# Distribution of the first-half output projections between the two mLSTM head groups

A Trainium2 kernel in Tile, reviewed for correctness before it was run.

## The reference

~~~python
import math
import jax, jax.numpy as jnp
from jax import lax
import numpy as np
D_MODEL = 1024
BATCH = 1
SEQ = 1024
DEPTH = 1
D_MIX = D_MODEL
ATTN_HEADS = 8
ATTN_HEAD_DIM = 64
ATTN_WIDTH = ATTN_HEADS * ATTN_HEAD_DIM
MLSTM_HEADS = 4
MLSTM_HEAD_DIM = 128
MLSTM_WIDTH = MLSTM_HEADS * MLSTM_HEAD_DIM
DILATED_PATTERNS = ((128, 1), (512, 4), (2048, 16))
ATTN_BLOCK = 128
ROPE_THETA = 500000.0
ROPE_DIM = ATTN_HEAD_DIM // 4
CONV_WIDTH = 4
MLSTM_CHUNK = 64
D_FF = 4 * D_MODEL
PLE_DIM = 256
RMS_EPS = 1e-6
IN_PROJ_WIDTH = 3 * ATTN_WIDTH + 4 * MLSTM_WIDTH + 2 * MLSTM_HEADS
kernel_name = "hymba_dilated_attn_mlstm_block"
def rms_norm(x, g):
    xf = x.astype(jnp.float32)
    y = xf * lax.rsqrt(jnp.mean(xf * xf, axis=-1, keepdims=True) + RMS_EPS)
    return (y * g.astype(jnp.float32)).astype(x.dtype)
def partial_rope(x, pos):
    half = ROPE_DIM // 2
    inv_freq = jnp.power(ROPE_THETA, -jnp.arange(half, dtype=jnp.float32) / half)
    ang = pos.astype(jnp.float32)[:, None] * inv_freq[None, :]
    cos, sin = jnp.cos(ang), jnp.sin(ang)
    xr = x[..., :ROPE_DIM].astype(jnp.float32)
    x1, x2 = xr[..., :half], xr[..., half:]
    rot = jnp.concatenate([x1 * cos - x2 * sin, x2 * cos + x1 * sin], axis=-1)
    return jnp.concatenate([rot.astype(x.dtype), x[..., ROPE_DIM:]], axis=-1)
def dilated_window_partial(q, k, v, window, dilation):
    B, H, S, hd = q.shape
    n_back = window // dilation
    L = S // dilation
    nb = -(-L // ATTN_BLOCK)
    Lp = nb * ATTN_BLOCK
    blk = ATTN_BLOCK
    def to_sub(t):
        t = t.reshape(B, H, L, dilation, hd).transpose(0, 1, 3, 2, 4)
        t = jnp.pad(t, ((0, 0), (0, 0), (0, 0), (0, Lp - L), (0, 0)))
        return t.reshape(B, H, dilation, nb, blk, hd)
    def with_prev(t):
        prev = jnp.pad(t, ((0, 0), (0, 0), (0, 0), (1, 0), (0, 0), (0, 0)))[:, :, :, :-1]
        return jnp.concatenate([prev, t], axis=4)
    qs = to_sub(q)
    kb = with_prev(to_sub(k))
    vb = with_prev(to_sub(v))
    s = jnp.einsum('bhrnqd,bhrnkd->bhrnqk', qs, kb) * (1.0 / math.sqrt(hd))
    qi = jnp.arange(blk)[:, None]
    ki = jnp.arange(2 * blk)[None, :]
    dist = qi + blk - ki
    key_pos = jnp.arange(nb)[:, None, None] * blk + ki[None] - blk
    valid = (dist >= 0) & (dist <= n_back) & (key_pos >= 0)
    s = jnp.where(valid, s, -jnp.inf)
    m = jnp.max(s, axis=-1)
    pexp = jnp.exp(s - m[..., None])
    den = jnp.sum(pexp, axis=-1)
    num = jnp.einsum('bhrnqk,bhrnkd->bhrnqd', pexp, vb)
    def back_vec(t):
        t = t.reshape(B, H, dilation, Lp, hd)[:, :, :, :L]
        return t.transpose(0, 1, 3, 2, 4).reshape(B, H, S, hd)
    def back_scalar(t):
        t = t.reshape(B, H, dilation, Lp)[:, :, :, :L]
        return t.transpose(0, 1, 3, 2).reshape(B, H, S)
    return back_vec(num), back_scalar(m), back_scalar(den)
def dilated_attention(q, k, v):
    parts = [dilated_window_partial(q, k, v, w, d) for (w, d) in DILATED_PATTERNS]
    m_all = jnp.max(jnp.stack([pm for (_, pm, _) in parts]), axis=0)
    num = sum(pn * jnp.exp(pm - m_all)[..., None] for (pn, pm, _) in parts)
    den = sum(pd * jnp.exp(pm - m_all) for (_, pm, pd) in parts)
    return num / den[..., None]
def mlstm_chunkwise(q, k, v, i_pre, f_pre):
    B, H, S, dh = q.shape
    Lc = MLSTM_CHUNK
    nc = S // Lc
    k = k * (1.0 / math.sqrt(dh))
    logf = jax.nn.log_sigmoid(f_pre)
    def chunks(t):
        t = t.reshape(B, H, nc, Lc, *t.shape[3:])
        return jnp.moveaxis(t, 2, 0)
    xs = (chunks(q), chunks(k), chunks(v), chunks(i_pre), chunks(logf))
    causal = jnp.tril(jnp.ones((Lc, Lc), dtype=bool))
    def step(carry, inp):
        C, n, m = carry
        qc, kc, vc, ic, fc = inp
        b = jnp.cumsum(fc, axis=-1)
        log_d = b[..., :, None] - b[..., None, :] + ic[..., None, :]
        log_d = jnp.where(causal, log_d, -jnp.inf)
        log_inter = b + m[..., None]
        m_t = jnp.maximum(log_inter, jnp.max(log_d, axis=-1))
        w_intra = jnp.exp(log_d - m_t[..., None])
        w_inter = jnp.exp(log_inter - m_t)
        qk = jnp.einsum('bhtd,bhsd->bhts', qc, kc) * w_intra
        num = (w_inter[..., None] * jnp.einsum('bhtd,bhde->bhte', qc, C)
               + jnp.einsum('bhts,bhse->bhte', qk, vc))
        den = w_inter * jnp.einsum('bhtd,bhd->bht', qc, n) + jnp.sum(qk, axis=-1)
        h = num / jnp.maximum(jnp.abs(den), jnp.exp(-m_t))[..., None]
        b_last = b[..., -1]
        log_s = b_last[..., None] - b + ic
        m_new = jnp.maximum(b_last + m, jnp.max(log_s, axis=-1))
        decay = jnp.exp(b_last + m - m_new)
        ws = jnp.exp(log_s - m_new[..., None])
        C_new = decay[..., None, None] * C + jnp.einsum('bhs,bhsd,bhse->bhde', ws, kc, vc)
        n_new = decay[..., None] * n + jnp.einsum('bhs,bhsd->bhd', ws, kc)
        return (C_new, n_new, m_new), h
    init = (jnp.zeros((B, H, dh, dh), jnp.float32),
            jnp.zeros((B, H, dh), jnp.float32),
            jnp.zeros((B, H), jnp.float32))
    _, hs = lax.scan(step, init, xs)
    return jnp.moveaxis(hs, 0, 2).reshape(B, H, S, dh)
def causal_short_conv(x, w, b):
    S = x.shape[1]
    xp = jnp.pad(x, ((0, 0), (CONV_WIDTH - 1, 0), (0, 0)))
    return sum(w[j] * xp[:, j:j + S] for j in range(CONV_WIDTH)) + b
def split_heads(t, n_heads, hd):
    B, S, _ = t.shape
    return t.reshape(B, S, n_heads, hd).transpose(0, 2, 1, 3)
def merge_heads(t):
    B, H, S, hd = t.shape
    return t.transpose(0, 2, 1, 3).reshape(B, S, H * hd)
def setup_inputs(seed: int = 0) -> dict:
    key = jax.random.key(seed)
    ks = jax.random.split(key, 20)
    f32 = jnp.float32
    def nrm(k, shape, scale):
        return jax.random.normal(k, shape, f32) * scale
    x = jax.random.normal(ks[0], (BATCH, SEQ, D_MODEL), f32)
    p = jax.random.normal(ks[1], (DEPTH, BATCH, SEQ, PLE_DIM), f32)
    norm_mix_g = 1.0 + nrm(ks[2], (DEPTH, D_MODEL), 0.02)
    w_in = nrm(ks[3], (DEPTH, D_MODEL, IN_PROJ_WIDTH), D_MODEL ** -0.5)
    conv_w = nrm(ks[4], (DEPTH, CONV_WIDTH, 2 * MLSTM_WIDTH), CONV_WIDTH ** -0.5)
    conv_b = nrm(ks[5], (DEPTH, 2 * MLSTM_WIDTH), 0.01)
    i_bias = nrm(ks[6], (DEPTH, MLSTM_HEADS), 0.1)
    f_bias = (jnp.linspace(3.0, 6.0, MLSTM_HEADS, dtype=f32)[None, :]
              + nrm(ks[7], (DEPTH, MLSTM_HEADS), 0.1))
    gate_b = jnp.concatenate([i_bias, f_bias], axis=-1)
    mlstm_norm_g = 1.0 + nrm(ks[8], (DEPTH, MLSTM_WIDTH), 0.02)
    w_out = nrm(ks[9], (DEPTH, D_MIX, D_MODEL), D_MIX ** -0.5)
    norm_mlp_g = 1.0 + nrm(ks[10], (DEPTH, D_MODEL), 0.02)
    w_up = nrm(ks[11], (DEPTH, D_MODEL, D_FF), D_MODEL ** -0.5)
    w_down = nrm(ks[12], (DEPTH, D_FF, D_MODEL), D_FF ** -0.5)
    norm_ple_g = 1.0 + nrm(ks[13], (DEPTH, D_MODEL), 0.02)
    w_ple_gate = nrm(ks[14], (DEPTH, D_MODEL, D_MODEL), D_MODEL ** -0.5)
    w_ple = nrm(ks[15], (DEPTH, PLE_DIM, D_MODEL), PLE_DIM ** -0.5)
    final_norm_g = 1.0 + nrm(ks[16], (D_MODEL,), 0.02)
    return {"x": x, "p": p, "norm_mix_g": norm_mix_g, "w_in": w_in,
            "conv_w": conv_w, "conv_b": conv_b, "gate_b": gate_b,
            "mlstm_norm_g": mlstm_norm_g, "w_out": w_out, "norm_mlp_g": norm_mlp_g,
            "w_up": w_up, "w_down": w_down, "norm_ple_g": norm_ple_g,
            "w_ple_gate": w_ple_gate, "w_ple": w_ple, "final_norm_g": final_norm_g}
def reference(x, p, norm_mix_g, w_in, conv_w, conv_b, gate_b, mlstm_norm_g, w_out,
              norm_mlp_g, w_up, w_down, norm_ple_g, w_ple_gate, w_ple, final_norm_g):
    B, S, _ = x.shape
    pos = jnp.arange(S, dtype=jnp.int32)
    A, M = ATTN_WIDTH, MLSTM_WIDTH
    h = x
    for layer in range(DEPTH):
        u = rms_norm(h, norm_mix_g[layer])
        proj = u @ w_in[layer]
        aq = proj[..., 0:A]
        ak = proj[..., A:2 * A]
        av = proj[..., 2 * A:3 * A]
        o0 = 3 * A
        mqk = proj[..., o0:o0 + 2 * M]
        mv = proj[..., o0 + 2 * M:o0 + 3 * M]
        mo = proj[..., o0 + 3 * M:o0 + 4 * M]
        gates = (proj[..., o0 + 4 * M:] + gate_b[layer]).astype(jnp.float32)
        qa = partial_rope(split_heads(aq, ATTN_HEADS, ATTN_HEAD_DIM), pos).astype(jnp.float32)
        ka = partial_rope(split_heads(ak, ATTN_HEADS, ATTN_HEAD_DIM), pos).astype(jnp.float32)
        va = split_heads(av, ATTN_HEADS, ATTN_HEAD_DIM).astype(jnp.float32)
        attn_out = merge_heads(dilated_attention(qa, ka, va)).astype(h.dtype)
        qk_c = jax.nn.silu(causal_short_conv(mqk, conv_w[layer], conv_b[layer]))
        qm = split_heads(qk_c[..., :M], MLSTM_HEADS, MLSTM_HEAD_DIM).astype(jnp.float32)
        km = split_heads(qk_c[..., M:], MLSTM_HEADS, MLSTM_HEAD_DIM).astype(jnp.float32)
        vm = split_heads(mv, MLSTM_HEADS, MLSTM_HEAD_DIM).astype(jnp.float32)
        i_pre = gates[..., :MLSTM_HEADS].transpose(0, 2, 1)
        f_pre = gates[..., MLSTM_HEADS:].transpose(0, 2, 1)
        hm = mlstm_chunkwise(qm, km, vm, i_pre, f_pre)
        hm = hm * lax.rsqrt(jnp.mean(hm * hm, axis=-1, keepdims=True) + RMS_EPS)
        hm = hm * mlstm_norm_g[layer].astype(jnp.float32).reshape(MLSTM_HEADS, 1, MLSTM_HEAD_DIM)
        mlstm_out = (jax.nn.sigmoid(mo.astype(jnp.float32)) * merge_heads(hm)).astype(h.dtype)
        mix = jnp.concatenate([attn_out, mlstm_out], axis=-1)
        h = h + mix @ w_out[layer]
        u = rms_norm(h, norm_mlp_g[layer])
        h = h + jnp.square(jax.nn.relu(u @ w_up[layer])) @ w_down[layer]
        gate = jax.nn.sigmoid(rms_norm(h, norm_ple_g[layer]) @ w_ple_gate[layer])
        h = h + gate * (p[layer] @ w_ple[layer])
    return rms_norm(h, final_norm_g)
_first_inputs = setup_inputs
def setup_inputs(seed=0):
    import zlib
    import numpy as np
    out = dict(_first_inputs(seed))
    spreads = {}
    factors = {'norm_mix_g': 4.22,
     'conv_b': 8.0,
     'mlstm_norm_g': 7.916,
     'norm_mlp_g': 3.517,
     'norm_ple_g': 8.0,
     'final_norm_g': 2.862}
    for name, (base, spread) in spreads.items():
        noise = np.random.default_rng([zlib.crc32(name.encode()), seed]).standard_normal(out[name].shape)
        drawn = base * np.exp(spread * noise) if base else spread * noise
        out[name] = __import__('jax').numpy.asarray(drawn.astype(out[name].dtype))
    for name, factor in factors.items():
        out[name] = (out[name] * factor).astype(out[name].dtype)
    return out
_drawn_inputs = setup_inputs
def setup_inputs(seed=0):
    import zlib
    import numpy as np
    out = dict(_drawn_inputs(seed))
    spreads = {}
    factors = {'conv_b': 8.0,
     'mlstm_norm_g': 9.291,
     'norm_ple_g': 200.0,
     'final_norm_g': 23.245,
     'norm_mlp_g': 3.235,
     'p': 8.0,
     'w_ple_gate': 8.0,
     'w_ple': 8.0}
    for name, (base, spread) in spreads.items():
        noise = np.random.default_rng([zlib.crc32(name.encode()), seed]).standard_normal(out[name].shape)
        drawn = base * np.exp(spread * noise) if base else spread * noise
        out[name] = __import__('jax').numpy.asarray(drawn.astype(out[name].dtype))
    for name, factor in factors.items():
        out[name] = (out[name] * factor).astype(out[name].dtype)
    return out
~~~

## The kernel before

This version deadlocked:

~~~text
DeadlockException: Deadlock detected!
Tile mv_5501 (needed by I-5505, InstTensorCopy from kernel.py::68) is waiting for a slot of tag 'op' of pool 'op' (bufs=14); all of that tag's slots are held by h_5327, h_5363, h_5399, h_5435, mk_5477, mk_5478, mk_5495, mk_5496, mq_5471, mq_5472, mq_5489, mq_5490, mv_5483, mv_5484.
Tile mph_5688 (needed by I-5690, InstTensorCopy from kernel.py::68) is waiting for a slot of tag 'mph' (without tag= or offset=, a tile's tag is its name) of pool 'cp' (bufs=3); all of that tag's slots are held by mph_5631, mph_5650, mph_5669.
Tile w_5781 (needed by I-5782, InstDMACopy from kernel.py::363) is waiting for a slot of tag 'w' (without tag= or offset=, a tile's tag is its name) of pool 'cp' (bufs=4); all of that tag's slots are held by w_5680, w_5733, w_5749, w_5765.
Tile wo_h_6240 (needed by I-6242, InstTensorCopy from kernel.py::62) is waiting for a slot of tag 'wh' of pool 'wp' (bufs=3); all of that tag's slots are held by wo_h_6115, wo_h_6151, wo_h_6187.
Tile wo_r_6317 (needed by I-6318, InstDMACopy from kernel.py::59) is waiting for a slot of tag 'wr' of pool 'wp' (bufs=2); all of that tag's slots are held by wo_r_6238, wo_r_6277.
Tile st_5812 (needed by I-5813, InstMatmult from kernel.py::75) is waiting for a slot of tag 'st' (without tag= or offset=, a tile's tag is its name) of pool 'psst' (bufs=2); all of that tag's slots are held by st_5777, st_5793.
[cut]
~~~

~~~python
import math
from contextlib import ExitStack
import numpy as np
import concourse.bass as bass
import concourse.tile as tile
from concourse import mybir
from concourse._compat import with_exitstack
F32 = mybir.dt.float32
F32R = mybir.dt.float32r
AF = mybir.ActivationFunctionType
ALU = mybir.AluOpType
PSUM = bass.MemoryType.PSUM
DRAM = bass.MemoryType.DRAM
P = 128
D = 1024
T = 1024
KT = D // P
CH = 512
NCH = T // CH
NB = T // P
AH, AHD = 8, 64
MH, MHD = 4, 128
FF = 4096
PLE = 256
EPS = 1e-6
THETA = 500000.0
PATTERNS = ((128, 1), (512, 4), (2048, 16))
LOW = -1.0e38
C_GMIX, C_GMLP, C_GPLE, C_GFIN = 0, 8, 16, 24
C_CW = 32
C_CB = 64
C_MG = 72
C_GB = 76
NCOL = 80
@with_exitstack
def layer_kernel(ctx, tc, xT, wqk, wv, wgate, wmv, wmqk, wmo, wout, wup, wdown, wpg, wple, pT,
                 cols, cosT, sinT, biasT, identT, maskT, outT):
    nc = tc.nc
    V, S, G, PE = nc.vector, nc.scalar, nc.gpsimd, nc.tensor
    const = ctx.enter_context(tc.tile_pool(name="const", bufs=1))
    act = ctx.enter_context(tc.tile_pool(name="act", bufs=8))
    op = ctx.enter_context(tc.tile_pool(name="op", bufs=14))
    wp = ctx.enter_context(tc.tile_pool(name="wp", bufs=3))
    dram = ctx.enter_context(tc.tile_pool(name="dram", bufs=1, space=DRAM))
    def pair(name, dt=F32R):
        t = act.tile([P, 2, T], dt, name=name, tag="act")
        return t[:, 0], t[:, 1]
    def unit(name, dt=F32R):
        return op.tile([P, T], dt, name=name, tag="op")
    ident = const.tile([P, P], F32, name="ident")
    col = const.tile([P, NCOL], F32, name="col")
    nc.sync.dma_start(col, cols)
    ones = const.tile([P, 1], F32, name="ones")
    V.memset(ones, 1.0)
    mhalf = const.tile([P, NB], F32, name="mhalf")
    V.memset(mhalf, -0.5)
    def load_w(src, name, n=KT * P, eng=V):
        raw = wp.tile([P, KT * P], F32, name=name + "_r", tag="wr", bufs=2)
        nc.sync.dma_start(raw[:, :n], src)
        hi = wp.tile([P, KT * P], F32R, name=name + "_h", tag="wh")
        lo = wp.tile([P, KT * P], F32R, name=name + "_l", tag="wl")
        S.copy(hi[:, :n], raw[:, :n])
        eng.tensor_tensor(lo[:, :n], raw[:, :n], hi.bitcast(F32)[:, :n], op=ALU.subtract)
        return hi, lo
    def split(hl, src, scale=None):
        hi, lo = hl
        if scale is None:
            S.copy(hi, src)
            V.tensor_tensor(lo, src, hi.bitcast(F32), op=ALU.subtract)
        else:
            S.activation(hi, src, AF.Copy, scale=scale)
            V.scalar_tensor_tensor(lo, src, scale, hi.bitcast(F32), op0=ALU.mult, op1=ALU.subtract)
        return hl
    def mm3(ps, wh, wl, xh, xl, start, stop):
        PE.matmul(ps, wh, xh, start=start, stop=False)
        PE.matmul(ps, wh, xl, start=False, stop=False)
        PE.matmul(ps, wl, xh, start=False, stop=stop)
    def proj_chunk(pool, w, acts, evac, name, c, kt_w=P, m=P, off=0):
        wh, wl = w
        n = len(acts)
        ps = pool.tile([P, CH], F32, name=name, tag="mm")
        sl = slice(c * CH, (c + 1) * CH)
        for k in range(n):
            o = off + k * kt_w
            mm3(ps[:m], wh[:, o:o + m], wl[:, o:o + m], acts[k][0][:, sl], acts[k][1][:, sl], k == 0, k == n - 1)
        evac(ps, c, sl)
    def proj(*args, **kw):
        for c in range(NCH):
            proj_chunk(*args, c=c, **kw)
    def col_sum(ps, src, off=0, start=True, stop=True, n=NB):
        for j in range(n):
            PE.matmul(ps[:, off + j:off + j + 1], src[:, j * P:(j + 1) * P], ones, start=start,
                      stop=stop and (start or j == n - 1))
    def bcast_rows(ps, c, n=NB):
        for j in range(n):
            PE.transpose(ps[:, j * P:(j + 1) * P], c[:, j:j + 1].to_broadcast([P, P]), ident)
    def rstd_cols(dst, ssum, tmp):
        V.tensor_scalar(tmp, ssum, 1.0 / D, EPS, op0=ALU.mult, op1=ALU.add)
        G.tensor_tensor(dst, tmp, mhalf, op=ALU.pow)
    mixd = dram.tile([4, P, T], F32, name="mixd")
    qkd = dram.tile([2 * MH, P, T], F32, name="qkd")
    vd = dram.tile([2, P, NB, 256], F32, name="vd")
    sgd = dram.tile([MH, P, T], F32, name="sgd")
    arow = dram.tile([32, T], F32, name="arow")
    mix_scope = ExitStack()
    sm = mix_scope.enter_context(tc.tile_pool(name="sm", bufs=4))
    pmm = mix_scope.enter_context(tc.tile_pool(name="pmm", bufs=3, space=PSUM))
    at_scope = ExitStack()
    mp = at_scope.enter_context(tc.tile_pool(name="mp", bufs=2))
    pss = at_scope.enter_context(tc.tile_pool(name="pss", bufs=1, space=PSUM))
    pst = at_scope.enter_context(tc.tile_pool(name="pst", bufs=2, space=PSUM))
    psa = at_scope.enter_context(tc.tile_pool(name="psa", bufs=1, space=PSUM))
    rstdB = sm.tile([P, T], F32, name="rstdB", bufs=1)
    rcol = sm.tile([P, NB], F32, name="rcol", bufs=1)
    Bcol = sm.tile([P, NB, MH], F32, name="Bcol", bufs=1)
    emm = sm.tile([P, NB, MH], F32, name="emm", bufs=1)
    ghalf = sm.tile([P, MH], F32, name="ghalf", bufs=1)
    def temp(name):
        return mp.tile([P, T], F32, name=name, tag="P", bufs=3)
    X = []
    w0 = [load_w(wqk[4 * i], "wqk") for i in range(2)]
    ssum = psa.tile([P, CH], F32, name="ssum", tag="a")
    acc = {}
    for k in range(KT):
        xr = unit("xr", F32)
        nc.sync.dma_start(xr, xT[k])
        X.append(split(pair("x"), xr, col[:, C_GMIX + k:C_GMIX + k + 1]))
        S.activation(xr, xr, AF.Square)
        eng = G if k % 2 else V
        if eng in acc:
            eng.tensor_tensor(acc[eng], acc[eng], xr, op=ALU.add)
        else:
            acc[eng] = xr
    V.tensor_tensor(acc[V], acc[V], acc[G], op=ALU.add)
    col_sum(ssum, acc[V])
    nc.sync.dma_start(ident, identT)
    rtmp = sm.tile([P, NB], F32, name="rtmp", bufs=1)
    rstd_cols(rcol, ssum[:, :NB], rtmp)
    bps = pss.tile([P, T], F32, name="bps", tag="s")
    bcast_rows(bps, rcol)
    S.copy(rstdB, bps)
    S.mul(ghalf, col[:, C_MG:C_MG + MH], 0.5)
    biasS = mp.tile([P, T + P], F32, name="biasS", bufs=1)
    cosS = mp.tile([P, T], F32, name="cosS", bufs=1)
    sinS = mp.tile([P, T], F32, name="sinS", bufs=1)
    nc.sync.dma_start(cosS, cosT)
    nc.sync.dma_start(sinS, sinT)
    nc.sync.dma_start(biasS, biasT)
    V.tensor_tensor(cosS, cosS, rstdB, op=ALU.mult)
    V.tensor_tensor(sinS, sinS, rstdB, op=ALU.mult)
    R = 32
    def gates():
        graw, g1, g2, g3 = [unit("g", F32) for _ in range(4)]
        def ev(ps, c, sl):
            V.tensor_tensor(graw[:2 * R, sl], ps[:2 * R], rstdB[:2 * R, sl], op=ALU.mult)
        proj(pmm, load_w(wgate, "gw", KT * 64, G), X, ev, "g", kt_w=64, m=64)
        gb = col[:, C_GB:C_GB + 1]
        fr, t1, m, A, ir = g1[:R], g2[:R], g2[:R], g3[:R], graw[:R]
        S.activation(fr, graw[R:2 * R], AF.Identity, bias=gb[R:2 * R])
        S.activation(ir, ir, AF.Identity, bias=gb[:R])
        V.scalar_tensor_tensor(t1, fr, -1.0, fr, op0=ALU.mult, op1=ALU.max)
        S.activation(t1, t1, AF.Exp, scale=-1.0)
        S.activation(t1, t1, AF.Ln, bias=1.0)
        V.scalar_tensor_tensor(fr, fr, 0.0, t1, op0=ALU.min, op1=ALU.subtract)
        V.tensor_tensor_scan(m, fr, ir, 0.0, op0=ALU.add, op1=ALU.max)
        V.tensor_tensor(ir, ir, m, op=ALU.subtract)
        V.tensor_tensor(fr[:, 1:], fr[:, 1:], m[:, :T - 1], op=ALU.add)
        V.tensor_tensor(fr, fr, m, op=ALU.subtract)
        mk = temp("mk")[:R]
        nc.sync.dma_start(mk, maskT)
        V.tensor_tensor(fr, fr, mk, op=ALU.mult)
        V.tensor_tensor_scan(A, mk, fr, 0.0, op0=ALU.mult, op1=ALU.add)
        nc.sync.dma_start(arow, A)
        V.tensor_tensor(ir, ir, A, op=ALU.subtract)
        bp = psa.tile([P, CH], F32, name="bp", tag="a")
        for kb in range(NB):
            PE.transpose(bp[:, kb * R:(kb + 1) * R], ir[:, kb * P:(kb + 1) * P], ident[:R, :R])
            PE.transpose(bp[:, 256 + kb * R:256 + (kb + 1) * R], m[:, kb * P:(kb + 1) * P], ident[:R, :R])
        for kb in range(NB):
            S.copy(Bcol[:, kb], bp[:, kb * R + kb:kb * R + R:NB])
        S.activation(emm, bp[:, 256:512].rearrange("p (b h k) -> p b h k", b=NB, h=MH)[:, :, :, 0],
                     AF.Exp, scale=-1.0)
    def values(src, evac, name, eng=G):
        w = [load_w(src[i], name, eng=eng) for i in range(2)]
        for tb in range(NB):
            ps = pmm.tile([P, CH], F32, name=name + "p", tag="mm")
            ts = slice(tb * P, (tb + 1) * P)
            for k in range(KT):
                wh, wl = w[k // 4]
                o = (k % 4) * 256
                mm3(ps[:, :256], X[k][0][:, ts], X[k][1][:, ts], wh[:, o:o + 256], wl[:, o:o + 256],
                    k == 0, k == KT - 1)
            evac(ps, tb)
    def attn_values(hf, eng=G):
        VV = [[unit("vv").rearrange("p (b c) -> p b c", c=256) for _ in range(2)] for _ in range(2)]
        def ev(ps, tb):
            r = rcol[:, tb:tb + 1]
            for i in range(2):
                src = ps[:, i * P:(i + 1) * P].rearrange("p (a c) -> p a c", a=2)
                vv = VV[i][tb // 4][:, tb % 4].rearrange("p (u c) -> p u c", c=64)
                hi, lo = vv[:, 0::3], vv[:, 1:3]
                S.activation(hi, src, AF.Copy, scale=r)
                V.scalar_tensor_tensor(lo, src, r, hi.bitcast(F32), op0=ALU.mult, op1=ALU.subtract)
        values(wv[hf], ev, "av", eng)
        return VV
    def rope(ps, sl):
        q = mp.tile([P, CH], F32, name="q")
        sh = mp.tile([P, CH], F32, name="sh")
        V.stream_shuffle(sh, ps, [i ^ 8 if i < 16 else i for i in range(32)])
        V.tensor_tensor(q, ps, cosS[:, sl], op=ALU.mult)
        G.tensor_tensor(sh, sh, sinS[:, sl], op=ALU.mult)
        V.tensor_tensor(q, q, sh, op=ALU.add)
        return q
    KSC = -1.0 / math.sqrt(AHD)
    def project_qk(p, w=None):
        QS = [unit("qs") for _ in range(2)]
        KD = [unit("kd") for _ in range(2)]
        KL = unit("kl")
        def ev_q(ps, c, sl):
            q = rope(ps, sl)
            S.copy(QS[0][0:64, sl], q[0:64])
            S.copy(QS[1][64:128, sl], q[64:128])
            V.tensor_tensor(QS[0][64:128, sl], q[0:64], QS[0][0:64, sl].bitcast(F32), op=ALU.subtract)
            V.tensor_tensor(QS[1][0:64, sl], q[64:128], QS[1][64:128, sl].bitcast(F32), op=ALU.subtract)
        def ev_k(ps, c, sl):
            q = rope(ps, sl)
            for a in range(2):
                for b in range(2):
                    S.activation(KD[a][b * 64:(b + 1) * 64, sl], q[a * 64:(a + 1) * 64], AF.Copy, scale=KSC)
            for a in range(2):
                r = slice(a * 64, (a + 1) * 64)
                V.scalar_tensor_tensor(KL[r, sl], q[r], KSC, KD[a][r, sl].bitcast(F32),
                                       op0=ALU.mult, op1=ALU.subtract)
        proj(pmm, w[0] if w else load_w(wqk[p], "wq", eng=G), X, ev_q, "q")
        proj(pmm, w[1] if w else load_w(wqk[4 + p], "wk", eng=G), X, ev_k, "k")
        return QS, KD, KL
    def attention(p, VV, qk):
        QS, KD, KL = qk
        for a in range(2):
            hr = slice(a * 64, (a + 1) * 64)
            lr = slice((1 - a) * 64, (2 - a) * 64)
            for j in range(NB // 2):
                nk = (2 * j + 2) * P
                probs = []
                for i in (2 * j, 2 * j + 1):
                    s = pss.tile([P, T], F32, name="s", tag="s")
                    qs = slice(i * P, (i + 1) * P)
                    for o in range(0, nk, CH):
                        ks = slice(o, min(o + CH, nk))
                        PE.matmul(s[:, ks], QS[a][:, qs], KD[a][:, ks], start=True, stop=False)
                        PE.matmul(s[:, ks], QS[a][hr, qs], KL[hr, ks], start=False, stop=True)
                    pr = temp("pr")
                    mn = sm.tile([P, 1], F32, name="mn")
                    b0 = (NB - 1 - i) * P
                    V.tensor_tensor_reduce(pr[:, :nk], s[:, :nk], biasS[:, b0:b0 + nk], 1.0, -2 * LOW,
                                           op0=ALU.add, op1=ALU.min, accum_out=mn)
                    den = sm.tile([P, 1], F32, name="den")
                    S.activation(pr[:, :nk], pr[:, :nk], AF.Exp, scale=-1.0, bias=mn, accum_out=den)
                    V.reciprocal(den, den)
                    S.activation(pr[:, :nk], pr[:, :nk], AF.Copy, scale=den)
                    probs.append(pr)
                av = psa.tile([P, CH], F32, name="av", tag="a")
                nsb = 2 * j + 2
                for s2 in range(nsb // 2):
                    tp = pst.tile([P, 2, 256], F32, name="tp", tag="t")
                    for u in range(2):
                        sb = slice((2 * s2 + u) * P, (2 * s2 + u + 1) * P)
                        for i in range(2):
                            PE.transpose(tp[:, u, i * P:(i + 1) * P], probs[i][:, sb], ident)
                    ph = mp.tile([P, 2, 256], F32R, name="ph", tag="ph")
                    pl = mp.tile([P, 2, 256], F32R, name="pl", tag="pl")
                    split((ph, pl), tp)
                    for u in range(2):
                        vs = VV[s2 // 2][:, 2 * (s2 % 2) + u, a * P:(a + 1) * P]
                        PE.matmul(av[:, :256], vs, ph[:, u], start=s2 == 0 and u == 0, stop=False)
                        PE.matmul(av[:, :256], vs, pl[:, u], start=False, stop=2 * s2 + u == nsb - 1)
                o = mp.tile([P, 256], F32, name="o")
                S.copy(o[hr, :256], av[lr, :256])
                V.tensor_tensor(o[hr, :256], o[hr, :256], av[hr, :256], op=ALU.add)
                nc.sync.dma_start(mixd[p, hr, 2 * j * P:(2 * j + 2) * P], o[hr, :256])
    def mvalues(hf, stage):
        st = {}
        def ev(ps, tb):
            if tb % 2 == 0:
                st[0] = stage("v")[:, :CH].rearrange("p (b c) -> p b c", b=2)
            S.activation(st[0][:, tb % 2], ps[:, :256], AF.Copy, scale=rcol[:, tb:tb + 1])
            if tb % 2:
                nc.sync.dma_start(vd[hf, :, tb - 1:tb + 1], st[0])
        values(wmv[hf], ev, "mv")
    def conv_silu(ct, stage):
        w = lambda j: col[:, C_CW + ct * 4 + j:C_CW + ct * 4 + j + 1]
        prev = []
        def ev(ps, c, sl):
            x, y = stage("cx"), stage("cy")[:, :CH]
            V.tensor_tensor(x[:, 3:], ps, rstdB[:, sl], op=ALU.mult)
            if c == 0:
                V.memset(x[:, :3], 0.0)
                prev.append(x)
            else:
                V.tensor_copy(x[:, :3], prev[0][:, CH:])
            V.tensor_scalar(y, x[:, 3:], w(3), col[:, C_CB + ct:C_CB + ct + 1], op0=ALU.mult, op1=ALU.add)
            for j in (2, 1, 0):
                V.scalar_tensor_tensor(y, x[:, j:j + CH], w(j), y, op0=ALU.mult, op1=ALU.add)
            t = x[:, :CH]
            S.activation(t, y, AF.Tanh, scale=0.5)
            V.scalar_tensor_tensor(y, t, 1.0, y, op0=ALU.add, op1=ALU.mult)
            nc.sync.dma_start(qkd[ct, :, sl], y)
        proj(pmm, load_w(wmqk[ct], "wm", eng=G), X, ev, "m")
    def out_gate(h, stage):
        def ev(ps, c, sl):
            sg = stage("sg")[:, :CH]
            V.tensor_tensor(sg, ps, rstdB[:, sl], op=ALU.mult)
            S.activation(sg, sg, AF.Tanh, scale=0.5)
            V.tensor_scalar(sg, sg, 1.0, ghalf[:, h:h + 1], op0=ALU.add, op1=ALU.mult)
            nc.sync.dma_start(sgd[h, :, sl], sg)
        proj(pmm, load_w(wmo[h], "wo", eng=G), X, ev, "mo")
    def stage(name):
        return mp.tile([P, CH + 3], F32, name=name, tag="stage", bufs=3)
    qk = project_qk(0, w0)
    gates()
    VV = attn_values(0, V)
    attention(0, VV[0], qk)
    qk = project_qk(1)
    conv_silu(0, stage)
    conv_silu(4, stage)
    attention(1, VV[1], qk)
    qk = project_qk(2)
    VV = attn_values(1)
    conv_silu(1, stage)
    conv_silu(5, stage)
    attention(2, VV[0], qk)
    qk = project_qk(3)
    conv_silu(2, stage)
    conv_silu(6, stage)
    attention(3, VV[1], qk)
    conv_silu(3, stage)
    conv_silu(7, stage)
    at_scope.close()
    psst = mix_scope.enter_context(tc.tile_pool(name="psst", bufs=2, space=PSUM, reuse_waits="tile"))
    psn = mix_scope.enter_context(tc.tile_pool(name="psn", bufs=2, space=PSUM, reuse_waits="tile"))
    psf = mix_scope.enter_context(tc.tile_pool(name="psf", bufs=1, space=PSUM, reuse_waits="tile"))
    cp = mix_scope.enter_context(tc.tile_pool(name="cp", bufs=3, reuse_waits="tile"))
    def half(name, bufs=3):
        return cp.tile([P, CH], F32, name=name, bufs=bufs)
    def stage(name):
        return cp.tile([P, CH], F32, name=name, tag="stage", bufs=2)
    def load_split(src, scale, name, dst):
        r = cp.tile([P, T], F32, name="r", bufs=2)
        nc.sync.dma_start(r, src)
        return split(dst, r, scale)
    def mlstm(h, c, q, k, v, out):
        num = psn.tile([P, CH], F32, name="num", tag="n")
        dsum = half("dsum", 2)
        nkb = (c + 1) * CH // P
        for kb in range(nkb):
            t0 = max(kb * P, c * CH)
            n = (c + 1) * CH - t0
            ts, ks = slice(t0, t0 + n), slice(kb * P, (kb + 1) * P)
            st = psst.tile([P, CH], F32, name="st", tag="st")
            mm3(st[:, :n], k[0][:, ks], k[1][:, ks], q[0][:, ts], q[1][:, ts], True, True)
            w = half("w", 4)
            r = h * NB + kb
            nc.sync.dma_start(w[:, :n], arow[r:r + 1, ts].to_broadcast([P, n]))
            if kb * P >= c * CH:
                G.affine_select(w[:, :P], w[:, :P], pattern=[[1, P]], compare_op=ALU.is_ge,
                                fill=2 * LOW, base=0, channel_multiplier=-1)
            S.activation(w[:, :n], w[:, :n], AF.Exp, bias=Bcol[:, kb, h:h + 1])
            V.tensor_tensor(w[:, :n], w[:, :n], st[:, :n], op=ALU.mult)
            if kb == 0:
                G.tensor_copy(dsum, w)
            else:
                G.tensor_tensor(dsum[:, CH - n:], dsum[:, CH - n:], w[:, :n], op=ALU.add)
            ph = cp.tile([P, CH], F32R, name="mph")
            pl = cp.tile([P, CH], F32R, name="mpl")
            split((ph[:, :n], pl[:, :n]), w[:, :n])
            mm3(num[:, CH - n:], v[0][:, ks], v[1][:, ks], ph[:, :n], pl[:, :n], kb == 0, kb == nkb - 1)
        cl = slice(c * CH, (c + 1) * CH)
        sg = half("sgl")
        nc.sync.dma_start(sg, sgd[h, :, cl])
        sq = stage("sq")
        S.activation(sq, num, AF.Square)
        V.tensor_tensor(sg, sg, num, op=ALU.mult)
        nt = CH // P
        fb = psf.tile([P, CH], F32, name="cs", tag="f")
        col_sum(fb, sq, 0, n=nt)
        col_sum(fb, dsum, nt, n=nt)
        c2 = sm.tile([P, 2 * nt], F32, name="c2", bufs=2)
        V.tensor_copy(c2, fb[:, :2 * nt])
        n2, dn = c2[:, :nt], c2[:, nt:]
        V.scalar_tensor_tensor(dn, dn, -1.0, dn, op0=ALU.mult, op1=ALU.max)
        V.tensor_tensor(dn, dn, emm[:, c * nt:(c + 1) * nt, h], op=ALU.max)
        V.tensor_tensor(dn, dn, dn, op=ALU.mult)
        V.tensor_scalar(n2, n2, 1.0 / MHD, None, op0=ALU.mult)
        V.scalar_tensor_tensor(n2, dn, EPS, n2, op0=ALU.mult, op1=ALU.add)
        V.tensor_scalar(n2, n2, 1e-37, None, op0=ALU.max)
        fcol = sm.tile([P, nt], F32, name="fcol", bufs=2)
        G.tensor_tensor(fcol, n2, mhalf[:, :nt], op=ALU.pow)
        fb = psf.tile([P, CH], F32, name="fb", tag="f")
        bcast_rows(fb, fcol, nt)
        V.tensor_tensor(sg, sg, fb, op=ALU.mult)
        split((out[0][:, cl], out[1][:, cl]), sg)
    def operands(h):
        q = load_split(qkd[h], None, "mq", (unit("mq"), unit("mq")))
        k = load_split(qkd[MH + h], 0.25 / math.sqrt(MHD), "mk", (unit("mk"), unit("mk")))
        vv = (unit("mv"), unit("mv"))
        vr = cp.tile([P, NB, P], F32, name="r", bufs=2)
        nc.sync.dma_start(vr, vd[h // 2, :, :, (h % 2) * P:(h % 2 + 1) * P])
        split(vv, vr.rearrange("p b c -> p (b c)"))
        return q, k, vv
    def add_to(k):
        def ev(ps, c, sl):
            V.tensor_tensor(h[k][:, sl], h[k][:, sl], ps, op=ALU.add)
        return ev
    def out_first(k):
        t = unit("h", F32)
        nc.sync.dma_start(t, xT[k])
        h.append(t)
        proj(pmm, load_w(wout[0, k], "wo", KT // 2 * P), mixa, add_to(k), "o")
    h = []
    mvalues(0, stage)
    out_gate(0, stage)
    out_gate(1, stage)
    mixm = [pair("mixm") for _ in range(MH)]
    mixa = []
    for g in range(2):
        ops = [operands(2 * g + i) for i in range(2)]
        for c in range(NCH):
            for i in range(2):
                mlstm(2 * g + i, c, *ops[i], mixm[2 * g + i])
        if g == 0:
            mvalues(1, stage)
            out_gate(2, stage)
            out_gate(3, stage)
            mixa += [load_split(mixd[p], None, "mixa", pair("mixa")) for p in range(4)]
        for k in range(4):
            out_first(4 * g + k)
    mix_scope.close()
    with ExitStack() as tail:
        tl = tail.enter_context(tc.tile_pool(name="tl", bufs=2, reuse_waits="tile"))
        hid = tail.enter_context(tc.tile_pool(name="hid", bufs=4, reuse_waits="tile"))
        pmm = tail.enter_context(tc.tile_pool(name="pmm2", bufs=6, space=PSUM, reuse_waits="tile"))
        psx = tail.enter_context(tc.tile_pool(name="psx", bufs=1, space=PSUM, reuse_waits="tile"))
        rB = tl.tile([P, T], F32, name="rB", bufs=1)
        def ztile(name):
            return tl.tile([P, T], F32, name=name, tag="z")
        def normed(name, k):
            if k == KT - 1:
                return pair(name)
            if k < 4:
                t = hid.tile([P, 2, T], F32R, name=name, tag="hid")
                return t[:, 0], t[:, 1]
            return unit(name), unit(name)
        def ssq(state, src):
            sq = ztile("sq") if state is not None else pair("state", F32)[0]
            S.activation(sq, src, AF.Square)
            if state is None:
                return sq
            V.tensor_tensor(state, state, sq, op=ALU.add)
            return state
        def rstd_rows(state):
            cs = psx.tile([P, T], F32, name="cs2", tag="x")
            col_sum(cs, state)
            a = tl.tile([P, NB], F32, name="ra", tag="ra")
            b = tl.tile([P, NB], F32, name="rb", tag="rb")
            rstd_cols(b, cs[:, :NB], a)
            bp = psx.tile([P, T], F32, name="bp2", tag="x")
            bcast_rows(bp, b)
            S.copy(rB, bp)
        def finish(k, state, gcol):
            state = ssq(state, h[k])
            return state, split(normed("hg", k), h[k], col[:, gcol + k:gcol + k + 1])
        state, hg = None, []
        for k in range(KT):
            proj(pmm, load_w(wout[1, k], "wo", KT // 2 * P), mixm, add_to(k), "o")
            state, o = finish(k, state, C_GMLP)
            hg.append(o)
        rstd_rows(state)
        GR = 4
        NG = FF // P // GR
        state, hp = None, []
        for g in range(NG):
            hidden = []
            for f in range(GR):
                z = ztile("z")
                def ev(ps, c, sl):
                    V.scalar_tensor_tensor(z[:, sl], ps, 0.0, rB[:, sl], op0=ALU.max, op1=ALU.mult)
                proj(pmm, load_w(wup[g * GR + f], "wu"), hg, ev, "u")
                S.activation(z, z, AF.Square)
                hidden.append(split(pair("hidden"), z))
            for k2 in range(KT // 2):
                w = load_w(wdown[g, k2], "wd")
                for i in range(2):
                    k = 2 * k2 + i
                    proj(pmm, w, hidden, add_to(k), "d", off=i * GR * P)
                    if g == NG - 1:
                        state, o = finish(k, state, C_GPLE)
                        hp.append(o)
        rstd_rows(state)
        pp = []
        for k in range(PLE // P):
            pr = ztile("pr2")
            nc.sync.dma_start(pr, pT[k])
            pp.append(split(pair("pp"), pr))
        wpl = []
        for k in range(2):
            pr = ztile("wr2")
            nc.sync.dma_start(pr, wple[k])
            wpl.append(split(pair("wpl"), pr))
        gate = {}
        def ev_gate(k):
            def ev(ps, c, sl):
                ga = ztile("ga")[:, :CH]
                V.tensor_tensor(ga, ps, rB[:, sl], op=ALU.mult)
                S.activation(ga, ga, AF.Tanh, scale=0.5)
                gate[k, c] = ga
            return ev
        def ev_emb(k):
            def ev(ps, c, sl):
                ga = gate[k, c]
                V.scalar_tensor_tensor(ga, ga, 1.0, ps, op0=ALU.add, op1=ALU.mult)
                V.scalar_tensor_tensor(h[k][:, sl], ga, 0.5, h[k][:, sl], op0=ALU.mult, op1=ALU.add)
            return ev
        fin = {}
        def embed(w, k, c):
            sl = slice(c * CH, (c + 1) * CH)
            proj_chunk(pmm, w, hp, ev_gate(k), "pg", c)
            proj_chunk(pmm, wpl[k // 4], pp, ev_emb(k), "pl", c, off=(k % 4) * 2 * P)
            if k == 0:
                if c == 0:
                    fin[0], fin[1] = [t[:, :CH] for t in pair("fin", F32)]
                S.activation(fin[c], h[k][:, sl], AF.Square)
            else:
                sq = ztile("sq3")[:, :CH]
                S.activation(sq, h[k][:, sl], AF.Square)
                V.tensor_tensor(fin[c], fin[c], sq, op=ALU.add)
        def final(c):
            nt = CH // P
            sl = slice(c * CH, (c + 1) * CH)
            cs = psx.tile([P, T], F32, name="cs3", tag="x")
            col_sum(cs, fin[c], n=nt)
            a = tl.tile([P, nt], F32, name="ra3", tag="ra")
            b = tl.tile([P, nt], F32, name="rb3", tag="rb")
            V.tensor_scalar(a, cs[:, :nt], 1.0 / D, EPS, op0=ALU.mult, op1=ALU.add)
            G.tensor_tensor(b, a, mhalf[:, :nt], op=ALU.pow)
            bp = psx.tile([P, T], F32, name="bp3", tag="x")
            bcast_rows(bp, b, nt)
            for k in range(KT):
                if k % 4 == 0:
                    o4 = act.tile([P, 4, CH], F32, name="out", tag="act")
                o = o4[:, k % 4]
                V.scalar_tensor_tensor(o, h[k][:, sl], col[:, C_GFIN + k:C_GFIN + k + 1], bp[:, :CH],
                                       op0=ALU.mult, op1=ALU.mult)
                nc.sync.dma_start(outT[k, :, sl], o)
        LATE = 3
        for k in range(KT - LATE):
            w = load_w(wpg[k], "wpg")
            for c in range(NCH):
                embed(w, k, c)
        ws = [load_w(wpg[k], "wpg") for k in range(KT - LATE, KT)]
        for c in range(NCH):
            for i in range(LATE):
                embed(ws[i], KT - LATE + i, c)
            final(c)
def _tables():
    half = AHD // 4 // 2
    inv = np.power(np.float32(THETA), -np.arange(half, dtype=np.float32) / np.float32(half))
    ang = (np.arange(T, dtype=np.float32)[:, None] * inv[None]).astype(np.float32)
    c, s = np.cos(ang).T, np.sin(ang).T
    cosT = np.ones((P, T), np.float32)
    sinT = np.zeros((P, T), np.float32)
    for a in (0, 64):
        cosT[a:a + half], cosT[a + half:a + 2 * half] = c, c
        sinT[a:a + half], sinT[a + half:a + 2 * half] = -s, s
    dist = np.arange(P)[:, None] + (NB - 1) * P - np.arange(T + P)[None]
    mult = np.zeros(dist.shape)
    for w, d in PATTERNS:
        mult += (dist >= 0) & (dist % d == 0) & (dist // d <= w // d)
    bias = np.full(dist.shape, LOW, np.float32)
    bias[mult > 0] = np.log(mult[mult > 0])
    bias = -bias
    mask = (np.arange(T)[None] >= (np.arange(32) % NB)[:, None] * P).astype(np.float32)
    return cosT, sinT, bias.astype(np.float32), np.eye(P, dtype=np.float32), mask
def kernel(**inputs):
    import concourse.bacc as _bacc
    from concourse.bass_utils import run_bass_kernel_spmd as _run
    a = {n: np.asarray(v) for n, v in inputs.items()}
    def tiles(w):
        k, n = w.shape
        return w.reshape(k // P, P, n // P, P).transpose(2, 1, 0, 3).reshape(n // P, P, k)
    def vtiles(w):
        return w.reshape(2, 4, P, 2, 256).transpose(3, 0, 2, 1, 4).reshape(2, 2, P, T)
    def vec(v):
        return v.reshape(-1, P).T
    w_in = a["w_in"][0]
    cols = np.zeros((P, NCOL), np.float32)
    cols[:, C_GMIX:C_GMIX + 8] = vec(a["norm_mix_g"][0])
    cols[:, C_GMLP:C_GMLP + 8] = vec(a["norm_mlp_g"][0])
    cols[:, C_GPLE:C_GPLE + 8] = vec(a["norm_ple_g"][0])
    cols[:, C_GFIN:C_GFIN + 8] = vec(a["final_norm_g"])
    for j in range(4):
        cols[:, C_CW + j:C_CW + 32:4] = vec(a["conv_w"][0, j])
    cols[:, C_CB:C_CB + 8] = vec(a["conv_b"][0])
    cols[:, C_MG:C_MG + 4] = vec(a["mlstm_norm_g"][0])
    cols[:64, C_GB] = np.repeat(a["gate_b"][0], 8)
    wg = np.repeat(w_in[:, 3584:], 8, axis=1).reshape(KT, P, 64).transpose(1, 0, 2).reshape(P, KT * 64)
    wd = a["w_down"][0].reshape(8, 4, P, 4, 2, P).transpose(0, 3, 2, 4, 1, 5).reshape(8, 4, P, 1024)
    wpl = a["w_ple"][0].reshape(2, P, 2, 4, P).transpose(2, 1, 3, 0, 4).reshape(2, P, 1024)
    cosT, sinT, bias, ident, mask = _tables()
    arrays = {
        "xT": a["x"][0].T.reshape(KT, P, T), "wqk": tiles(w_in[:, :1024]), "wv": vtiles(w_in[:, 1024:1536]),
        "wgate": wg, "wmv": vtiles(w_in[:, 2560:3072]), "wmqk": tiles(w_in[:, 1536:2560]),
        "wmo": tiles(w_in[:, 3072:3584]), "wout": np.stack([tiles(a["w_out"][0][i * 512:(i + 1) * 512]) for i in range(2)]), "wup": tiles(a["w_up"][0]),
        "wdown": wd, "wpg": tiles(a["w_ple_gate"][0]), "wple": wpl,
        "pT": a["p"][0, 0].T.reshape(2, P, T), "cols": cols, "cosT": cosT, "sinT": sinT, "biasT": bias,
        "identT": ident, "maskT": mask,
    }
    arrays = {n: np.ascontiguousarray(v) for n, v in arrays.items()}
    nc = _bacc.Bacc("TRN2", target_bir_lowering=False, num_devices=1)
    args = [nc.dram_tensor(n, v.shape, mybir.dt.from_np(v.dtype), kind="ExternalInput").ap()
            for n, v in arrays.items()]
    args.append(nc.dram_tensor("outT", (KT, P, T), F32, kind="ExternalOutput").ap())
    with tile.TileContext(nc) as tc:
        layer_kernel(tc, *args)
    r = _run(nc, [arrays], core_ids=[0])
    out = np.asarray(r.results[0]["outT"]).reshape(D, T)
    return np.ascontiguousarray(out.T).reshape(1, T, D)
~~~

## The change

The output projection is split in two. The attention half (`wout[0]`) is added to the residual tiles during the mLSTM phase, and the mLSTM half (`wout[1]`) is added in the tail. The change runs two of the eight residual tiles' attention-half projections after the first pair of heads and the other six after the second pair. Two long-lived residual tiles and twelve operand tiles of the second pair then share the 14-slot `op` pool, and TensorE still has projection work between the head groups.

~~~diff
--- before.py
+++ after.py
@@ -431,10 +431,10 @@
             mvalues(1, stage)
             out_gate(2, stage)
             out_gate(3, stage)
             mixa += [load_split(mixd[p], None, "mixa", pair("mixa")) for p in range(4)]
-        for k in range(4):
-            out_first(4 * g + k)
+        for k in ((0, 1), (2, 3, 4, 5, 6, 7))[g]:
+            out_first(k)
     mix_scope.close()
     with ExitStack() as tail:
         tl = tail.enter_context(tc.tile_pool(name="tl", bufs=2, reuse_waits="tile"))
         hid = tail.enter_context(tc.tile_pool(name="hid", bufs=4, reuse_waits="tile"))
~~~

## The check

The check is the build for the chip, then a run in the instruction-level simulator with its race detector on. The run must end, and the outputs must be finite and agree with the reference within bounds. The ways it can end:

A. it passes
B. a data race: two accesses to the same memory (SBUF, PSUM or DRAM) that nothing orders, a PSUM bank conflict among them
C. a semaphore race: a wait that different increments can meet, or an increment or clear that is not ordered with a wait and can change what the wait sees
D. deadlock or hang: instructions wait on each other for ever, whether the build finds the cycle, the simulator stops, or the run times out
E. NaN or inf turns up in an output or on the way
F. wrong values: finite, but they differ from the reference by more than the check allows
G. a read of memory that was never written or still holds another tile's data, or an access out of bounds
H. the build refuses the kernel: no space, an operand or instruction that the hardware rules do not allow, or a check of the builder such as low-precision accumulation
I. the chip stops the program with an error

## The review, before the run

**Slots of `op` (14), the tag that blocked the earlier build.** `operands(h)` takes six units: two each for `mq`, `mk` and `mv`. One head group therefore needs 12. Each `out_first` takes one `h` unit that lives to the end of the kernel.
- Before: 4 `h` + 12 = 16 > 14. This matches the report, which shows four `h` and ten operands held and `mv_5501` waiting.
- After: 2 `h` + 12 = 14, an exact fit. `h[0]` and `h[1]` take the two slots left beside group 0's operands. Group 1's operands then take the twelve that group 0 releases.
- The remaining six `h` are first written after `mlstm(3, 1)`, when group 1's operands are dead, giving 8.
- In the tail, `normed` adds two units for each k = 4, 5, 6, so 8 + 6 = 14. The second set (`hp`) starts after the last `wup` projection has read `hg`. This fits.
- Attention and gate units are dead before `operands(0)`.

**Slots of `act` (8), the least trusted place.** `X` holds all eight until `out_gate(3, stage)`. In code order that comes after group 0's writes into `mixm[0]` and `mixm[1]`, so the scheduler must run the projections ahead of those splits.
- `mvalues(1)` and the gates need `stage` slots, queued behind four `sq` tiles.
- `sgl` has three slots, so the fourth `sg`, for `mlstm(1, 1)`, blocks.
- The fourth `sq` depends only on `num`. It is freed by `col_sum(fb, sq, 0, n=nt)`, which needs neither `sg` nor `mixm`.
- `psf` reaches the fourth `cs`, because the third `fb` is consumed by the third `sg`, which has a slot.
- So `X` can drain. The old report agrees: `wo_h_6115`, `wo_h_6151` and `wo_h_6187` are spaced 36 apart and are the last three `out_first` weights. The one for k = 4 was therefore already released, so `mixa` had been loaded and `X` freed. That part of the code is unchanged.
- Afterwards `act` holds `mixm` 4 + `mixa` 4 = 8 in group 1.
- In the tail, `state` takes a slot that `mixa` frees after `out_first(7)`. The end peaks at `hp[7]` 1, `pp` 2, `wpl` 2, `fin` 1 and `out` 2 = 8.

**Other tags.**
- `mm` (3), `wr` (2) and `wh`/`wl` (3) are not used by `mlstm`, so projections waiting for `h` cannot block it.
- `r` (2) serves `mixa` before group 1's operands, in code order.
- `hid` (4) holds `hg[0..3]`, then `hp[0..3]`.
- The three late `ws` weights fit in three slots.
- `z` (2): a chunk of `embed` needs at most `ga` and `sq3`.

**PSUM.** The mLSTM phase uses 3 + 2 + 2 + 1 = 8 banks; the tail uses 6 + 2 = 8. `num` starts once, at kb = 0, over all 512 columns. Later kb add to the same or narrower column ranges without a start, so no second start clears an open group; the Trainium skill's PSUM page says such a clear covers the whole bank. Each `col_sum` column is a single start matmul with nothing left to accumulate.

**SBUF.** `act` 64, `op` 56 and `wp` 32 make 152 KiB. The attention phase adds about 54, just under the roughly 208 KiB the SBUF page gives as usable. No pool size changed.

**Indices.** `h.append(t)` must agree with `h[k]` in `add_to`. The order 0, 1, then 2 to 7 keeps it so. `mixa` has four entries before the first `out_first`. `wout[0, k]` is `[P, 512]`, matching `KT // 2 * P`, and its rows are the attention features. `wout[1]` meets `mixm`. Each residual tile gets both halves once.

**Ordering.** DRAM tiles (`mixd`, `vd`, `sgd`, `qkd`, `arow`) and on-chip tiles are tracked by the framework. There are no hand-written semaphores. `reuse_waits="tile"` at the scope change is framework work and carries a small risk.

**Numerics.** The moved projections use the same products. The gate is steep because `norm_ple_g` is scaled by 1600, and hi/lo splitting is kept on every projection that feeds it. The mLSTM mask fill of -2e38 stays finite and Exp gives 0. The factors 2·2·0.25 of `conv_silu` and the `mk` scale cancel. No unwritten region is read: at kb = 0 `w` is full width.

Chances: A 0.77, B 0.03, C 0.01, D 0.09, E 0.01, F 0.05, G 0.02, H 0.02, I 0.00.

Forecast: A

## The result

The version passed the check.

## Why

**The `op` pool, 14 slots.** In the earlier build, `out_first(0)` to `out_first(3)` came first in code order and wrote four `h` units. The `operands(2)` and `operands(3)` calls came next, wanting twelve more. The units `h_5327`, `h_5363`, `h_5399` and `h_5435` are read and updated to the end of the tail, and the tail needs the heads of group 1. The later writer, `mv_5501`, therefore waited on four earlier holders that could not be released before it: 4 + 12 = 16 > 14.

The tile numbers fit this count. `mq` moves from 5471 to 5489 and `mv` from 5483 to 5501, 18 per `operands` call. So `mv_5501` is the first value tile of `operands(3)`, with ten operands already placed.

`for k in ((0, 1), (2, 3, 4, 5, 6, 7))[g]:` leaves two `h` units, and 2 + 12 = 14. The other six follow group 1's operands in code order. Since tiles of one tag are first written in code order, `h[2]` cannot take a slot ahead of an operand. A third `out_first` in group 0 would make 15 and should block the last `mv` tile the same way (not run).

**The tail's use of `op`.** Group 1's operands are dead by then. Eight `h` and the pairs from `return unit(name), unit(name)` for k = 4, 5, 6 again make 14. The second set starts in the last `wdown` group, after the last `wup` has read `hg`. One more k routed to `unit` would make 16 and should block (not run).

**The `act` pool, 8 slots.** `X` fills it until `out_gate(3, stage)`, while `split((out[0][:, cl], out[1][:, cl]), sg)` wants a slot earlier in code order. The projections must overtake those splits. They can, because the fourth `sq` is released by `col_sum(fb, sq, 0, n=nt)`, which needs neither `mixm` nor a fourth `sgl`.

The earlier build's report supports this. No operand of group 0 is among the `op` holders, so that group had finished with its operands, which by itself does not show that `X` had drained. The held weights `wo_h_6115`, `wo_h_6151` and `wo_h_6187` are 36 apart, the spacing of the four `h`. They fit the last three attention-half projections, so the weights before them had been used, and those projections read `mixa`.

**Blocked projections.** A projection waiting for its `h` holds `mm`, `wr`, `wh` or `wl` slots. `mlstm` takes PSUM from `psst`, `psn` and `psf` and loads no weight, so it cannot wait for those slots.

**PSUM sums.** `num` gets its start at kb = 0, over all 512 columns, and later kb only add. The Trainium skill's PSUM page says a starting matmul clears the written bits of the whole bank and overwrites the elements it writes, so a start on each later kb would have lost sums.

**Indices.** `h.append(t)` and `h[k]` agree only while k runs 0 to 7 in order, and the new tuples keep that. Leaving out 2 would put `h[3]` out of range at the first evacuation.

**What stays open.** The pass after a two-line change, read with the old report's slot list, shows that the `op` count was decisive. They do not show the final schedule, the numerical margin, or the cause of each other waiter in the old report, whose list is cut. Those waiters are consistent with knock-on blocking.

## On a chip

The simulator pass is not itself a run on the chip. The Trainium skill's page on ScalarE activation tables says the tables are fits with per-function error bounds, and the reference's inputs make the gate steep: `norm_ple_g` is scaled by 8 and then 200, and `w_ple_gate` by 8. Nothing shown compares a chip run with the reference.

## The review in hindsight

The forecast was right. The deciding step was the recount of `op` at two places that fit exactly: "After: 2 `h` + 12 = 14, an exact fit", and "8 + 6 = 14" in the tail. Counting the second place mattered, because the old build's report blames an earlier point and says nothing of whether the tail fits.

The review also did not stop at the tag that had blocked. It named `act` as least trusted, followed the fourth `sq`, `cs` and `sgl`, and used the old report's `wo_h` holders as evidence that `X` had drained. The old `op` holder list contains none of group 0's twelve operands; that absence shows that the matmuls reading them had run, but not by itself that `X` had drained.

A chance of 0.09 for deadlock was fair for two exact fits and one place that depends on reordering. No real flaw shows.

## What to carry to other kernels

When long-lived tiles share a tag with short-lived working sets, add the two at every phase, and count the later phases too, since a deadlock report shows the state in which the schedule stopped, not whether phases it did not reach would fit. For an exact fit, check that code order of first writes keeps later long-lived tiles behind the working set, and that no earlier holder's release waits on a later tile that does not fit beside the tiles still held. A deadlock report's holder lists also show, for the tags they name, what had already been released, which is evidence about unchanged parts of the next version.
